# A change to a kernel

A Trainium2 kernel in Tile for eight cores. Each change is traced through the code before it is run; then its result is given, and at the end why.

## The inputs

From the reference program:

~~~python
D_MODEL = 1024
BATCH = 1
SEQ = 256
DEPTH = 1
DEC_BATCH = 1
DEC_SEQ = 512
PAST_LEN = 128
DIFF_HEADS = 4
DIFF_HEAD_DIM = 64
DIFF_WIDTH = DIFF_HEADS * 2 * DIFF_HEAD_DIM
NA_HEADS = 8
NA_HEAD_DIM = 64
NA_WIDTH = NA_HEADS * NA_HEAD_DIM
GRID_W = 64
NA_WIN_ROWS = 8
NA_WIN_COLS = 16
NA_QCB = NA_WIN_COLS
NA_KCB = 2 * NA_WIN_COLS
NA_NCB = GRID_W // NA_QCB
GATE_WIDTH = 2 * D_MODEL
IN_SPLITS = [DIFF_WIDTH, 2 * DIFF_WIDTH, 3 * DIFF_WIDTH, 3 * DIFF_WIDTH + NA_WIDTH, 3 * DIFF_WIDTH + 2 * NA_WIDTH, 3 * DIFF_WIDTH + 3 * NA_WIDTH]
IN_WIDTH = 3 * DIFF_WIDTH + 3 * NA_WIDTH + GATE_WIDTH
T5_BUCKETS = 32
T5_MAX_DIST = 128
Q_BLOCK = 128
N_EXPERTS = 16
EXPERT_FF = 2816
CAPACITY_FACTOR = 2
EPS = 1e-6
kernel_name = "hybrid_diffattn_natten_ec_encoder"
~~~

The reference program's inputs, by name, type and shape, before any split over the cores:

~~~text
x_prompt: bfloat16 [1, 256, 1024]
x_sample: bfloat16 [1, 512, 1024]
norm1_g: bfloat16 [1, 1024]
w_in: bfloat16 [1, 1024, 5120]
diff_q_norm: bfloat16 [1, 64]
diff_k_norm: bfloat16 [1, 64]
lambda_q1: bfloat16 [1, 64]
lambda_k1: bfloat16 [1, 64]
lambda_q2: bfloat16 [1, 64]
lambda_k2: bfloat16 [1, 64]
diff_subln_g: bfloat16 [1, 128]
rel_bias: bfloat16 [32, 4]
na_q_norm: bfloat16 [1, 64]
na_k_norm: bfloat16 [1, 64]
na_rpb: bfloat16 [1, 8, 15, 31]
w_branch_diff: bfloat16 [1, 512, 1024]
w_branch_na: bfloat16 [1, 512, 1024]
w_out: bfloat16 [1, 1024, 1024]
norm2_g: bfloat16 [1, 1024]
w_router: bfloat16 [1, 1024, 16]
w_expert_gate: bfloat16 [1, 16, 1024, 2816]
w_expert_up: bfloat16 [1, 16, 1024, 2816]
w_expert_down: bfloat16 [1, 16, 2816, 1024]
~~~

## The kernel

This version passes the check below. Parts that the changes do not touch are left out, as marked.

~~~python
import numpy as np
import ml_dtypes
import concourse.bass as bass
import concourse.tile as tile
from concourse import mybir
F32 = mybir.dt.float32
BF = mybir.dt.bfloat16
FH = mybir.dt.float16
I32 = mybir.dt.int32
ALU = mybir.AluOpType
ACTF = mybir.ActivationFunctionType
AX = mybir.AxisListType
PSUM = bass.MemoryType.PSUM
ALLG = [list(range(8))]
NEG = -1e30
EPS = 1e-6
NCELL = 37
CELL = 4096
DEPTH = 3
def input_shard_spec():
    al = ("core_a", "core_b", "hbm")
    return {
        "rel_bias": (None, ("core_a", "core_b")),
        "na_rpb": (None, al, None, None),
        "w_expert_gate": (None, al, None, None),
        "w_expert_up": (None, al, None, None),
        "w_expert_down": (None, al, None, None),
    }
def _t5_onehot():
    rel = np.arange(-511, 512)
    n = np.abs(rel)
    nf = np.maximum(n, 1).astype(np.float32)
    lg = np.log(nf / np.float32(8)) / np.float32(np.log(16.0)) * np.float32(8)
    large = np.minimum(8 + lg.astype(np.int32), 15)
    for e, b in ((8, 8), (16, 10), (32, 12), (64, 14)):
        large[n == e] = b
    bucket = np.where(rel > 0, 16, 0) + np.where(n < 8, n, large)
    oh = np.zeros((32, 1024), np.float32)
    oh[bucket, np.arange(1023)] = 1.0
    return oh
def _na_consts():
    oh = np.zeros((15, 80), np.float32)
    for r in range(8):
        for q in range(8):
            oh[q - r + 7, (7 - r) * 8 + q] = 1
    for r in range(4):
        for q in range(4):
            oh[q - r + 7, 64 + (3 - r) * 4 + q] = 1
    m = np.zeros((128, 5, 256), np.float32)
    p = np.arange(128)
    cs = np.clip(np.arange(64) - 8, 0, 48)
    f = np.arange(256)
    for t, (c0, k0) in enumerate(((0, 0), (16, 8), (48, 32))):
        c = c0 + p // 8
        kc = k0 + f // 8
        ok = (kc[None] >= cs[c][:, None]) & (kc[None] < cs[c][:, None] + 16)
        m[:, t] = np.where(ok, 0, NEG)
    for t in range(2):
        c = 32 * t + p // 4
        kc = f // 4
        ok = (kc[None] >= cs[c][:, None]) & (kc[None] < cs[c][:, None] + 16)
        m[:, 3 + t] = np.where(ok, 0, NEG)
    return oh, np.ascontiguousarray(m[::-1]).reshape(128, 1280)
def kernel(tc, ins, outs):
    nc = tc.nc
    bf = ml_dtypes.bfloat16
    x_p, x_s = ins["x_prompt"], ins["x_sample"]
    w_in = ins["w_in"]
    oh_t5 = nc.inline_tensor(_t5_onehot().astype(bf), name="c_t5")
    na_oh, na_mask = _na_consts()
    c_naoh = nc.inline_tensor(na_oh.astype(bf), name="c_naoh")
    c_mask = nc.inline_tensor(na_mask.astype(bf), name="c_mask")
    iota = np.full((128, 96), -1, np.float32)
    iota[:32, :32] = np.arange(32)
    iota[32:96, 32:] = np.arange(64)
    iota2 = np.where(iota >= 0, 2 * iota - 511, 2000)
    eye = np.eye(128, dtype=np.float32)
    c_h = nc.inline_tensor(np.concatenate([eye, eye[::-1], iota, iota2], 1).astype(np.float16), name="c_h")
    c_one = nc.inline_tensor(np.ones((3, 128), np.float32).astype(bf), name="c_one")
    core = np.zeros((8, 128, 4), np.float32)
    sel = np.zeros((8, 48, 4, 96), np.float32)
    for c in range(8):
        a, b = np.arange(32), np.arange(64)
        low = np.zeros(128, np.int32)
        low[:32] = 511 - ((a % 4) * 64 + 8 * c + a // 4)
        low[32:96] = 511 - ((b % 8) * 64 + 8 * c + b // 8)
        core[c, :, 0] = low.view(np.float32)
        core[c, :, 1] = 1 - c % 2
        core[c, :, 2] = c % 2
        for j in range(2):
            for p in range(3):
                sel[c, p * 16 + 2 * c + j, 2 * j, :32] = 1
                sel[c, p * 16 + 2 * c + j, 2 * j + 1, 32:] = 1
    c_core = nc.inline_tensor(core, name="c_core")
    c_sel = nc.inline_tensor(sel.reshape(8, 48, 384).astype(bf), name="c_sel")
    pid = nc.partition_id()
    t5_d = nc.dram_tensor("t5_d", [1024], BF)
    na_d = nc.dram_tensor("na_d", [8, 63, 8], BF)
    na4_d = nc.dram_tensor("na4_d", [4, 127, 4], BF)
    from contextlib import ExitStack
    ctx = ExitStack()
    with ctx:
        ctx.enter_context(nc.allow_low_precision(reason="16-bit operands feed the PE"))
        ctx.enter_context(nc.allow_non_contiguous_dma(reason="small vectors and head slices"))
        X = ctx.enter_context(tc.tile_pool(name="mem", bufs=1, reuse_waits="tile"))
        PS = ctx.enter_context(tc.tile_pool(name="ps", bufs=1, space=PSUM))
        uid = [0]
        def T(shape, dt, name, off):
            uid[0] += 1
            return X.tile(shape, dt, name=f"{name}_{uid[0]}", offset=off)
        def nbytes(shape, dt):
            n = 4 if dt in (F32, I32) else 2
            for s in shape[1:]:
                n *= s
            return (n + 31) // 32 * 32
        class Bump:
            def __init__(self, start, end):
                self.o, self.end = start, end
            def __call__(self, shape, dt, name):
                t = T(shape, dt, name, self.take(nbytes(shape, dt)))
                return t
            def take(self, n):
                o = self.o
                self.o += (n + 31) // 32 * 32
                assert self.o <= self.end, (self.o, self.end)
                return o
        def pa(shape, dt=F32):
            return PS.tile(shape, dt, tag="pa", name="pa", bufs=3)
        def pb(shape, dt=F32):
            return PS.tile(shape, dt, tag="pb", name="pb", bufs=2)
        def pc(shape, dt=F32):
            return PS.tile(shape, dt, tag="pc", name="pc", bufs=3)
        S = [i * CELL for i in range(NCELL)]
        F = Bump(NCELL * CELL, 208 * 1024)
        cst = F([128, 448], FH, "cst")
        idb = F([128, 128], BF, "idb")
        onesblk = F([128, 128], F32, "onesblk")
        onesbf = F([128, 128], BF, "onesbf")
        junkv = T([128, 1024], BF, "junkv", S[9] + 2048)
        one3 = F([3, 128], BF, "one3")
        corec = F([128, 4], F32, "corec")
        g1 = F([128, 8], BF, "g1")
        g1f = F([128, 3, 8], F32, "g1f")
        gq = F([128, 2], BF, "gq")
        gqf = F([128, 2], F32, "gqf")
        gsub = F([128, 1], BF, "gsub")
# ... lines 147 to 200 left out
        mask = T([128, 5, 256], BF, "mask", o_he1)
        nc.gpsimd.memset(rpb[:], 0.0)
        nc.gpsimd.memset(onesblk[:], 0.0)
        nc.gpsimd.memset(onesblk[0:64, 0:64], 1.0 / 64)
        nc.gpsimd.memset(onesblk[64:128, 64:128], 1.0 / 64)
        nc.gpsimd.memset(onesbf[:], 1.0)
        nc.gpsimd.memset(epst[:], EPS)
        nc.gpsimd.memset(nhalf[:], -0.5)
        nc.scalar.activation(lsum[:, 0:1], epst[:], ACTF.Ln)
        nc.scalar.dma_start(out=cst[:], in_=c_h[:, :])
        nc.gpsimd.dma_start(out=g1[:], in_=ins["norm1_g"][0].rearrange("(k p) -> p k", p=128))
        for t in (1, 2):
            for i in range(2):
                nc.sync.dma_start(out=xt3[t][:, i, :], in_=xsrc[t][:, :, i, :])
        nc.scalar.dma_start(out=rpb[:, 48:79], in_=ins["na_rpb"][0, 0])
        for h in range(2):
            for j in range(2):
                nc.sync.dma_start(out=wqk[:, :, h, j, :], in_=wj[:, :, 3 * h + j, bass.ds(pid * 64, 64)])
        nc.scalar.dma_start(out=naoh[:], in_=c_naoh[:, :])
        nc.scalar.dma_start(out=t5c[:], in_=ins["rel_bias"][:, :])
        nc.scalar.dma_start(out=t5oh[:], in_=oh_t5[:, :])
        for t in (0,):
            for i in range(2):
                nc.sync.dma_start(out=xt3[t][:, i, :], in_=xsrc[t][:, :, i, :])
        nc.sync.dma_start(out=wraw[:, :, 256:384], in_=wv[:, :, bass.ds((pid // 2) * 128 + 1024, 128)])
        nc.sync.dma_start(out=wraw[:, :, 384:448], in_=wj[:, :, 5, bass.ds(pid * 64, 64)])
        nc.sync.dma_start(out=wraw[:, :, 448:704], in_=wv[:, :, bass.ds(pid * 256 + 3072, 256)])
        nc.gpsimd.dma_start(out=corec[:], in_=c_core[bass.ds(pid, 1), :, :].rearrange("a p o -> (a p) o"))
        nc.gpsimd.dma_start(out=one3[:], in_=c_one[:, :])
        for i, (a, b) in enumerate((("diff_q_norm", "na_q_norm"), ("diff_k_norm", "na_k_norm"))):
            nc.gpsimd.dma_start(out=gq[0:64, i : i + 1], in_=ins[a][0].unsqueeze(1))
            nc.gpsimd.dma_start(out=gq[64:128, i : i + 1], in_=ins[b][0].unsqueeze(1))
        for i, a in enumerate(("lambda_q1", "lambda_k1", "lambda_q2", "lambda_k2")):
            nc.gpsimd.dma_start(out=lamv[:, i, :], in_=ins[a][0:1, :].broadcast_to([128, 64]))
        m_ld = nc.sync.dma_start(out=mask[:], in_=c_mask[:, :].rearrange("p (t f) -> p t f", t=5))
        chain = []
        paced_last = []
        chain += [m_ld] * DEPTH
        def paced(out, in_):
            if paced_last:
                with tc.issue_after(paced_last[-1]):
                    d = nc.sync.dma_start(out=out, in_=in_)
            else:
                d = nc.sync.dma_start(out=out, in_=in_)
            paced_last.append(d.ins)
            if len(chain) >= DEPTH:
                tc.add_manual_dep(
# ... lines 248 to 250 left out
            chain.append(d)
        wgt = {}
        loads = []
        for e in range(2):
            for u in range(11):
                loads += [("gate", e, u), ("up", e, u)]
            loads += [("down", e, i) for i in range(12)]
        def load(idx):
            nm, e, i = loads[idx]
            cell = S[idx % NCELL]
            if nm == "down":
                q, f0 = i // 3, 8 * (i % 3)
                n = min(8, 22 - f0)
                t = T([128, n, 256], BF, "wd", cell)
                src = ins["w_expert_down"][0, e, f0 * 128 : (f0 + n) * 128, q * 256 : (q + 1) * 256].rearrange("(f p) c -> p f c", p=128)
            else:
                t = T([128, 8, 256], BF, "wg", cell)
                src = ins["w_expert_" + nm][0, e].rearrange("(k p) c -> p k c", p=128)[:, :, i * 256 : (i + 1) * 256]
            paced(t[:], src)
            wgt[nm, e, i] = t
        nc.vector.tensor_copy(out=idb[:], in_=idh)
        nc.vector.tensor_copy(out=g1f[:, 0, :], in_=g1[:])
# ... lines 273 to 285 left out
        def bias_rows():
            pn = pb([127, 80])
            nc.tensor.matmul(pn[:], lhsT=rpb[:], rhs=naoh[:], start=True, stop=True)
            nc.vector.tensor_copy(out=nar[:], in_=pn[:])
# ... lines 290 to 297 left out
            for h in range(2):
                pt = pb([1, 512])
                nc.tensor.matmul(pt[:], lhsT=t5c[:], rhs=t5oh[:, h * 512 : (h + 1) * 512], start=True, stop=True)
                nc.scalar.copy(out=t5row[:, h * 512 : (h + 1) * 512], in_=pt[:])
            nc.scalar.dma_start(out=t5_d[:].unsqueeze(0), in_=t5row[:])
        def transpose_x(t):
            pt = pc([128, 8, 128], BF)
            for k in range(8):
                nc.tensor.transpose(pt[:, k, :], x_tok[t][:, k * 128 : (k + 1) * 128], idb[:])
            if t in (3, 4, 0):
                nc.vector.tensor_copy(out=xT[:, :, t * 128 : (t + 1) * 128], in_=pt[:])
            else:
                nc.scalar.copy(out=xT[:, :, t * 128 : (t + 1) * 128], in_=pt[:])
        def warm(rhs, n, pool=None):
            lhs = idh if rhs.shape[0] == 128 else idh[0 : rhs.shape[0], 0:128]
            pw = (pool or pb)([128, 512])
            m = rhs.shape[1]
            for _ in range(n):
                nc.tensor.matmul(pw[:, 0:m], lhsT=lhs, rhs=rhs, start=True, stop=True)
# ... lines 317 to 334 left out
        for t in (0, 1):
            nc.vector.scalar_tensor_tensor(
                out=junkv[:], in0=x_tok[t], scalar=1.0, in1=x_tok[t], op0=ALU.mult, op1=ALU.mult, accum_out=ssx[:, t : t + 1]
            )
        nc.gpsimd.tensor_tensor(
            out=whi[:, :, 256:384], in0=wraw[:, :, 256:384], in1=g1f[:, 0, :].unsqueeze(2).broadcast_to([128, 8, 128]), op=ALU.mult,
        )
        for j in range(2):
            nc.gpsimd.tensor_scalar(out=g1f[:, 1 + j, :], in0=g1f[:, 0, :], scalar1=corec[:, 1 + j : 2 + j], scalar2=None, op0=ALU.mult)
            nc.gpsimd.tensor_tensor(
                out=whi[:, :, 384 + 64 * j : 448 + 64 * j], in0=wraw[:, :, 384:448],
                in1=g1f[:, 1 + j, :].unsqueeze(2).broadcast_to([128, 8, 64]), op=ALU.mult,
            )
        nc.vector.tensor_scalar(out=msx[:], in0=ssx[:], scalar1=1.0 / 1024, scalar2=EPS, op0=ALU.mult, op1=ALU.add)
        nc.vector.tensor_scalar(out=st[:, 0, :], in0=msx[:], scalar1=EPS, scalar2=None, op0=ALU.mult)
        nc.gpsimd.tensor_tensor(out=st[:, 1, :], in0=msx[:], in1=nhalf[:, 0:6], op=ALU.pow)
        rx = st[:, 1, :]
        rowt = []
        for w in range(2):
# ... lines 354 to 359 left out
            for t in range(6):
                nc.tensor.transpose(pt[:, t * 128 : (t + 1) * 128], p3[:, t, :], idb[:])
            row = T([3, 768], BF, "row", o_SMr - 1568 if w else o_ye + 2048)
            nc.vector.tensor_copy(out=row[:], in_=pt[:])
            rowt.append(row)
        rowe, rowr = rowt
        HB = Bump(o_hR, o_hR + 16384)
# ... lines 367 to 379 left out
        for t, sh in enumerate((0, -8, -16)):
            nc.gpsimd.dma_start(out=nB[:, t, :], in_=bass.AP(na_d, (sh + 16) * 8, [[8, 16], [504, 8], [1, 256]]))
        for t in range(2):
            nc.gpsimd.dma_start(out=nB[:, 3 + t, :], in_=bass.AP(na4_d, (32 - 32 * t) * 4, [[4, 32], [508, 4], [1, 256]]))
        nc.scalar.dma_start(out=tB[:], in_=bass.AP(t5_d, 0, [[1, 16], [64, 8], [1, 560]]))
        last_b = nc.scalar.dma_start(out=tBp[:], in_=bass.AP(t5_d, 256, [[1, 32], [64, 4], [1, 288]]))
        nc.gpsimd.tensor_tensor(out=nB[:], in0=nB[:], in1=mask[:], op=ALU.add)
        nc.sync.dma_start(out=xo[0:32, :], in_=x_p[0].rearrange("(r c) d -> c r d", c=64)[bass.ds(pid * 8, 8)])
        nc.sync.dma_start(out=xo[32:96, :], in_=x_s[0].rearrange("(r c) d -> c r d", c=64)[bass.ds(pid * 8, 8)])
        nc.sync.dma_start(out=g2b[:], in_=ins["norm2_g"][0:1, :].broadcast_to([96, 1024]))
        nc.gpsimd.dma_start(out=gsub[:], in_=ins["diff_subln_g"][0].unsqueeze(1))
        nc.gpsimd.dma_start(out=wr[:], in_=ins["w_router"][0].rearrange("(k p) e -> p k e", p=128))
        nc.gpsimd.dma_start(out=selt[:], in_=c_sel[bass.ds(pid, 1), :, :].rearrange("a p (t f) -> (a p) t f", t=4))
        nc.vector.tensor_copy(out=gqf[:], in_=gq[:])
        nc.vector.tensor_scalar(out=gqf[:, 0:1], in0=gqf[:, 0:1], scalar1=0.125, scalar2=None, op0=ALU.mult)
        nc.vector.tensor_scalar(out=gsf[:], in0=gsub[:], scalar1=0.8, scalar2=None, op0=ALU.mult)
        nc.gpsimd.tensor_tensor(out=lprod[:], in0=lamv[:, 0::2, :], in1=lamv[:, 1::2, :], op=ALU.mult)
        nc.vector.tensor_reduce(out=lsum[:], in_=lprod[:], axis=AX.X, op=ALU.add)
        for w, nm in ((wbd, "w_branch_diff"), (wbn, "w_branch_na")):
# ... lines 399 to 406 left out
        for k in range(0, 8, 4):
            nc.gpsimd.tensor_tensor(
                out=whg[:, k : k + 4, :], in0=wraw[:, k : k + 4, 448:704],
                in1=g1f[:, 0, k : k + 4].unsqueeze(2).broadcast_to([128, 4, 256]), op=ALU.mult,
# ... lines 411 to 417 left out
        def project(dst, g, a, b):
            for i, (wt, k) in enumerate([(wt, k) for wt in (whi, wlo) for k in range(8)]):
                nc.tensor.matmul(
                    dst, lhsT=wt[:, k, g * 128 : (g + 1) * 128], rhs=xT[:, k, a:b], start=(i == 0), stop=(i == 15),
                )
        def sums(dst, src, a, b):
            nc.tensor.matmul(dst, lhsT=onesblk[:], rhs=src, start=True, stop=False)
            nc.tensor.matmul(dst, lhsT=one3[:], rhs=rowe[:, a:b], start=False, stop=True)
        def vproj(ti):
            pv = pb([128, 256])
            for k in range(8):
                nc.tensor.matmul(pv[:], lhsT=xT[:, k, ti * 128 : (ti + 1) * 128], rhs=whi[:, k, 256:512], start=(k == 0), stop=(k == 7))
            return lambda: nc.vector.tensor_scalar(out=vv[:, ti, :], in0=pv[:], scalar1=rx[:, ti : ti + 1], scalar2=None, op0=ALU.mult)
        def rstd(i):
            return nc.scalar.activation(rs[:, i, :], rs[:, i, :], ACTF.Exp, scale=-0.5)
        def scaled(i):
            if i < 2:
# ... lines 435 to 437 left out
                parts = [(i, slice(256, 768), qf[:, i, :])]
            else:
                parts = []
                for g in range(2):
                    c2 = slice(g * 256, (g + 1) * 256)
                    nc.vector.scalar_tensor_tensor(
                        out=qf[:, i, c2], in0=pq[i][:, c2], scalar=gqf[:, g : g + 1], in1=rs[:, i, c2], op0=ALU.mult, op1=ALU.mult
                    )
                    parts.append((g, slice(0, 256), qf[:, i, c2]))
            for g, cs, f in parts:
                if g == 1:
                    nc.scalar.copy(out=hk[:, cs], in_=f)
                    nc.vector.tensor_tensor(out=lk[:, cs], in0=f, in1=hk[:, cs], op=ALU.subtract)
                else:
                    for h, r in enumerate(halves):
                        nc.scalar.copy(out=hq[h][r, cs], in_=f[r])
                        nc.vector.tensor_tensor(out=lq[h][r, cs], in0=f[r], in1=hq[h][r, cs], op=ALU.subtract)
        ET = mybir.EngineType
        with tc.manual_schedule(engines={ET.PE}):
            for g in range(2):
                pq[g] = pa([128, 512])
                project(pq[g][:], g, 256, 768)
                nc.scalar.activation(sq[:, g, :], pq[g][:], ACTF.Square)
            pq[2] = pa([128, 512])
            project(pq[2][:, 0:256], 0, 0, 256)
            pr1 = pb([128, 4])
            for i in range(3):
                t0 = 320 + 128 * i
                nc.tensor.matmul(pr1[:, i : i + 1], lhsT=rowr[:, t0 : t0 + 128], rhs=one3[:, 0:1], start=True, stop=True)
            nc.vector.tensor_copy(out=rxp[:, 0:3], in_=pr1[:, 0:3])
            rxb = T([128, 768], F32, "rxb", o_he1 + 2560)
# ... lines 469 to 478 left out
            o1 = nc.scalar.activation(rs[:, 1, :], pss[1][:], ACTF.Ln)
            with tc.issue_after(o1.ins):
                rstd(0)
                o2 = rstd(1)
# ... lines 483 to 487 left out
            for g in range(2):
                sums(pss[2][:, g * 256 : (g + 1) * 256], sq[:, 2, g * 256 : (g + 1) * 256], 0, 256)
            with tc.issue_after(o2.ins):
                o3 = nc.scalar.activation(rs[:, 2, :], pss[2][:], ACTF.Ln)
            with tc.issue_after(o3.ins):
                rstd(2)
                nc.scalar.activation(lsum[:], lsum[:], ACTF.Exp)
            vproj(3)()
            scaled(2)
        def vodd(i):
            t0 = 320 + 128 * i
            pv = pb([128, 128])
            for k in range(8):
                nc.tensor.matmul(pv[:], lhsT=xT[:, k, t0 : t0 + 128], rhs=whi[:, k, 384:512], start=(k == 0), stop=(k == 7))
            return lambda: nc.vector.tensor_scalar(out=vo[:, i, :], in0=pv[:], scalar1=rxp[:, i : i + 1], scalar2=None, op0=ALU.mult)
        gS = T([128, 8, 2, 96], FH, "gS", S[23])
        AB = Bump(o_work, S[29])
# ... lines 505 to 514 left out
        for i in range(4):
            units.append(dict(
                rows=dl, q=256 + 128 * i, k=(256, 768), dst=pT_s[:, :, i * 128 : (i + 1) * 128],
                bias=tB[:, 48 - 16 * i : 560 - 16 * i].rearrange("p (r c) -> p c r", r=8), pv="ds" if i == 3 else None,
            ))
        jobs = [(256 + 128 * j, 256 + 8 * k0, bi, k0) for j, (k0, bi) in enumerate(((0, 0), (8, 1), (24, 1), (32, 2)))]
        ns = []
        for q0, k0, bi, kk in jobs:
            if kk in (8, 24):
                vt = [vo[:, (kk - 8) // 16, :], vo[:, (kk - 8) // 16 + 1, :]]
            else:
                vt = [vv[:, 2 + kk // 16, 128:256], vv[:, 3 + kk // 16, 128:256]]
            ns.append(dict(rows=nl, q=q0, k=(k0, k0 + 256), bias=nB[:, bi, :], vt=vt, pv="n"))
# ... lines 528 to 531 left out
        for i in range(2):
            dp.append(dict(
                rows=dl, q=128 * i, k=(0, 256), dst=pT_p[:, :, i * 128 : (i + 1) * 128],
                bias=tBp[:, 32 - 32 * i : 288 - 32 * i].rearrange("p (r c) -> p c r", r=4), pv="dp" if i == 1 else None,
            ))
        units = [units[0], units[1], ns[0], units[2], ns[1], units[3], ns[2], dp[0], ns[3], dp[1], npr[0], npr[1]]
        def scores(u, i):
            n = u["k"][1] - u["k"][0]
            sc = pa([128, 512])
            r, ks, qs = u["rows"], slice(*u["k"]), slice(u["q"], u["q"] + 128)
            nc.tensor.matmul(sc[:, 0:n], lhsT=flip, rhs=u["bias"], start=True, stop=False)
            nc.tensor.matmul(sc[:, 0:n], lhsT=hq[r][:, qs], rhs=hk[:, ks], start=False, stop=False)
            nc.tensor.matmul(sc[:, 0:n], lhsT=lq[r][:, qs], rhs=hk[:, ks], start=False, stop=False)
            nc.tensor.matmul(sc[:, 0:n], lhsT=hq[r][:, qs], rhs=lk[:, ks], start=False, stop=True)
            u["sc"], u["n"] = sc, n
        def expo(u, i):
            n, sc = u["n"], u["sc"]
            nm = T([128, 1], F32, "nm", o_nm[i % 4])
            den = T([128, 1], F32, "den", o_den[i % 4])
            pr = T([128, 512], FH, "pr", o_pr[i % 4])
            nc.vector.tensor_reduce(out=nm[:], in_=sc[:, 0:n], axis=AX.X, op=ALU.max, negate=True)
            nc.scalar.activation(pr[:, 0:n], sc[:, 0:n], ACTF.Exp, bias=nm[:], accum_out=den[:])
            u["pr"], u["den"] = pr, den
        def norm(u, i):
            n, pr, den = u["n"], u["pr"], u["den"]
            nc.vector.reciprocal(out=den[:], in_=den[:])
            nc.vector.tensor_scalar(out=pr[:, 0:n], in0=pr[:, 0:n], scalar1=den[:], scalar2=None, op0=ALU.mult)
        def transp(u, i):
            n, pr = u["n"], u["pr"]
            pt = pb([128, 4, 128], FH)
            for j in range(n // 128):
                nc.tensor.transpose(pt[:, j, :], pr[:, j * 128 : (j + 1) * 128], idh)
            u["pt"] = pt
        def copy_pt(u, i):
            n, pt = u["n"], u["pt"]
            if "dst" in u:
                dst = u["dst"]
            else:
                pTn = T([128, 2, 128], FH, "pTn", o_pTn[i % 4])
                dst = pTn[:]
            if i % 2:
                nc.vector.tensor_copy(out=dst, in_=pt[:, 0 : n // 128, :])
            else:
                nc.scalar.copy(out=dst, in_=pt[:, 0 : n // 128, :])
            u["pT"] = dst
        def attend(u, i):
            if u["pv"] == "n":
                py = pc([128, 128])
                for j in range(2):
                    nc.tensor.matmul(py[:], lhsT=u["vt"][j], rhs=u["pT"][:, j, :], start=(j == 0), stop=(j == 1))
                q0 = u["q"]
                if q0 < 256:
                    od, o = oS[:, q0 // 32 : q0 // 32 + 4, 1, 0:32], 4
                else:
                    od, o = oS[:, (q0 - 256) // 64 : (q0 - 256) // 64 + 2, 1, 32:96], 2
                u["ev"] = lambda: nc.vector.tensor_copy(out=od, in_=py[:].rearrange("p (o i) -> p o i", o=o))
            elif u["pv"] is not None:
                src, vt0, nt = (pT_s, 2, 4) if u["pv"] == "ds" else (pT_p, 0, 2)
                po = pc([128, 512])
                m = nt * 128
                for j in range(nt):
                    nc.tensor.matmul(po[:, 0:m], lhsT=vv[:, vt0 + j, 0:128], rhs=src[:, j, :], start=(j == 0), stop=(j == nt - 1))
                od = oS[:, :, 0, 0:32] if nt == 2 else oS[:, :, 0, 32:96]
                u["ev"] = lambda: nc.scalar.copy(out=od, in_=po[:, 0:m].rearrange("p (o t) -> p o t", o=8))
        def gate(g, a, b):
            n = b - a
            pg = pa([128, 512])
            for k in range(8):
                nc.tensor.matmul(
                    pg[:, 0:n], lhsT=whg[:, k, g * 128 : (g + 1) * 128], rhs=xT[:, k, a:b], start=(k == 0), stop=(k == 7),
                )
            def ev():
                gt = T([128, 512], F32, "gt", gt0 + 2048 * g)
                nc.vector.tensor_tensor(out=gt[:, 0:n], in0=pg[:, 0:n], in1=rxb[:, a:b], op=ALU.mult)
                dst = gS[:, :, g, 0:32] if a == 0 else gS[:, :, g, 32:96]
                return nc.scalar.activation(dst, gt[:, 0:n].rearrange("p (o t) -> p o t", o=8), ACTF.Tanh, scale=0.5)
            return ev
# ... lines 609 to 613 left out
        fev = {}
        with tc.manual_schedule(engines={ET.PE, ET.DVE, ET.Activation}):
            late = []
            for i in range(nu + 3):
# ... lines 618 to 644 left out
            for g in range(2):
                last_t = late[2 + g]()
        with tc.issue_after(last_t.ins):
            nc.scalar.activation(lsum[:, 0:1], epst[:], ACTF.Ln)
        load(17)
        def fl(t):
            return t[:].rearrange("p a b c -> p (a b c)") if len(t.shape) == 4 else t[:].rearrange("p a b -> p (a b)")
        A2A = dict(rearrange="R p (S f) -> S p (R f)", sizes={"f": 192})
        AG = dict(repeat="R p f -> S p R f")
        with tc.collective(replica_groups=ALLG, shared_outs=[fl(oR), fl(gR)], sems=2) as cc:
            s0, s1 = cc.sems
            i0 = cc.remote_dma_broadcast_einops(fl(oR), fl(oS), remote_sem=s0, **A2A)
            cc.wait_inc(s0, i0, acquire=[fl(oR)])
            i1 = cc.remote_dma_broadcast_einops(fl(gR), fl(gS), remote_sem=s1, **A2A)
            cc.wait_inc(s1, i1, acquire=[fl(gR)])
            chain += [cc.triggers[0]] * DEPTH
        load(18)
        chain += [last_t] * DEPTH
        for i in range(19, 27):
            load(i)
        M = Bump(o_he0, o_he0 + 4224 + 6144 + 1600 + 3072 + 4096)
# ... lines 666 to 674 left out
        nc.vector.tensor_tensor(out=yN[:], in0=oR[:, 0::2, 1, :], in1=oR[:, 1::2, 1, :], op=ALU.add)
        pss_ = pb([128, 384])
        nc.tensor.matmul(pss_[:], lhsT=onesbf[:], rhs=asq[:].rearrange("p a b -> p (a b)"), start=True, stop=True)
        rsaf = rsa[:].rearrange("p a b -> p (a b)")
# ... lines 679 to 682 left out
        for h in range(2):
            bn = pa([128, 4, 96])
            bns.append(bn)
            for c in range(4):
# ... lines 687 to 710 left out
        xg = M([96, 1024], F32, "xg")
        warm(yD[:].rearrange("p a b -> p (a b)"), 7, pa)
        px = [pb([96, 512]), pb([96, 512])]
        for kh in range(2):
            for h in range(2):
                for k in range(4 * kh, 4 * kh + 4):
                    tp = nc.tensor.matmul(px[h][:], lhsT=mT[:, k, :], rhs=wo[:, k, h * 512 : (h + 1) * 512], start=(k == 0), stop=(k == 7))
        with tc.issue_after(tp.ins):
            warm(mT[:, 0:5, :].rearrange("p a b -> p (a b)"), 8, pa)
        for h in range(2):
            hc = slice(h * 512, (h + 1) * 512)
# ... lines 722 to 724 left out
        for h in range(2):
            hc = slice(h * 512, (h + 1) * 512)
            (nc.gpsimd, nc.vector)[h].tensor_tensor(out=xg[:, hc], in0=x2[:, hc], in1=g2b[:, hc], op=ALU.mult)
        nc.vector.tensor_scalar(out=ms2[:], in0=ss2[:, 0:1], scalar1=ss2[:, 1:2], scalar2=EPS, op0=ALU.add, op1=ALU.add)
        nc.gpsimd.tensor_tensor(out=rs2[:], in0=ms2[:], in1=nhalf[0:96, 0:1], op=ALU.pow)
        nc.vector.tensor_scalar(out=hS[:, 0:512], in0=xg[:, 0:512], scalar1=rs2[:], scalar2=None, op0=ALU.mult)
        nc.scalar.activation(hS[:, 512:1024], xg[:, 512:1024], ACTF.Copy, scale=rs2[:])
        hR = T([96, 2, 8, 512], FH, "hR", o_hR)
        hT = M([128, 8, 96], FH, "hT")
        for h in range(2):
# ... lines 735 to 737 left out
            if h == 0:
                nc.scalar.copy(out=hT[:, 0:4, :], in_=pt[:])
            else:
                nc.vector.tensor_copy(out=hT[:, 4:8, :], in_=pt[:])
        pl = pa([96, 16])
        for k in range(8):
            tl = nc.tensor.matmul(pl[:], lhsT=hT[:, k, :], rhs=wr[:, k, :], start=(k == 0), stop=(k == 7))
        with tc.issue_after(tl.ins):
            warm(hT[:, 0:5, :].rearrange("p a b -> p (a b)"), 4)
        nm = sm2([96, 1], F32, "nm2")
        den = sm2([96, 1], F32, "den2")
        aff = sm2([96, 16], F32, "aff")
        key = sm2([96, 16], F32, "key")
        kr1 = sm2([96, 16], F32, "kr1")
        k3 = sm2([96, 3, 16], BF, "k3")
        nc.vector.tensor_reduce(out=nm[:], in_=pl[:], axis=AX.X, op=ALU.max, negate=True)
        last_x = nc.scalar.activation(aff[:], pl[:], ACTF.Exp, bias=nm[:], accum_out=den[:])
        with tc.issue_after(last_x.ins):
            nc.scalar.activation(ss2[:, 0:1], nhalf[0:96, 0:1], ACTF.Silu)
        nc.vector.reciprocal(out=den[:], in_=den[:])
        nc.vector.tensor_scalar(out=aff[:], in0=aff[:], scalar1=den[:], scalar2=1e-30, op0=ALU.mult, op1=ALU.max)
        nc.vector.tensor_scalar(out=key[:].bitcast(I32), in0=aff[:].bitcast(I32), scalar1=-512, scalar2=None, op0=ALU.bitwise_and)
        nc.vector.tensor_scalar(
            out=key[:].bitcast(I32), in0=key[:].bitcast(I32), scalar1=corec[0:96, 0:1].bitcast(I32), scalar2=None, op0=ALU.bitwise_or
        )
        nc.vector.tensor_copy(out=k3[:, 0, :], in_=key[:])
        nc.vector.tensor_tensor(out=kr1[:], in0=key[:], in1=k3[:, 0, :], op=ALU.subtract)
        nc.vector.tensor_copy(out=k3[:, 1, :], in_=kr1[:])
        nc.vector.tensor_tensor(out=k3[:, 2, :], in0=kr1[:], in1=k3[:, 1, :], op=ALU.subtract)
        pk = pa([48, 96], BF)
        tk = nc.tensor.transpose(pk[:], k3[:].rearrange("p a b -> p (a b)"), idb[0:96, 0:96])
        with tc.issue_after(tk.ins):
            warm(hT[:, 0:5, :].rearrange("p a b -> p (a b)"), 3)
        nc.vector.tensor_copy(out=kS[:], in_=pk[:])
        with tc.collective(replica_groups=ALLG, shared_outs=[hR[:], kR[:]], sems=3) as cc:
            s0, s1, s2 = cc.sems
            i0 = cc.remote_dma_broadcast_einops(hR[:, 0, :, :], hS[:, 0:512], remote_sem=s0, **AG)
            i1 = cc.remote_dma_broadcast_einops(kR[:], kS[:], remote_sem=s1, **AG)
            cc.wait_inc(s1, i1, acquire=[kR[:]])
            i2 = cc.remote_dma_broadcast_einops(hR[:, 1, :, :], hS[:, 512:1024], remote_sem=s2, **AG)
            cc.wait_inc(s0, i0, acquire=[hR[:, 0, :, :]])
            cc.wait_inc(s2, i2, acquire=[hR[:, 1, :, :]])
            chain += [cc.triggers[0]] * DEPTH
        for i in range(27, 28):
            load(i)
        chain += [cc.triggers[1]] * DEPTH
        for i in range(28, 29):
            load(i)
        for i in range(29, 37):
            load(i)
        with tc.manual_schedule(engines={ET.PE}):
            pkc = pb([96, 8, 2])
            for r in range(8):
                nc.tensor.matmul(pkc[:, r, :], lhsT=kR[:, r, :], rhs=selt[:, 0::2, 0], start=True, stop=True)
            rows = []
            for j in range(2):
                pr = pa([96, 512])
                nc.tensor.matmul(pr[:, 256:512], lhsT=selt[:, 2 * j + 1, :], rhs=kR[:, 4:8, 32:96], start=True, stop=True)
                nc.tensor.matmul(pr[:, 0:256], lhsT=selt[:, 2 * j + 1, :], rhs=kR[:, 0:4, 32:96], start=True, stop=False)
                nc.tensor.matmul(pr[:, 0:256], lhsT=selt[:, 2 * j, :], rhs=kR[:, :, 0:32], start=False, stop=True)
                rows.append(pr)
            sm3 = Bump(o_small, o_small + 1024)
            kc = sm3([96, 8, 2], F32, "kc")
            nkc = sm3([96, 8, 2], F32, "nkc")
            nc.vector.tensor_copy(out=kc[:], in_=pkc[:])
            nc.vector.tensor_scalar(out=nkc[:], in0=kc[:], scalar1=-1.0, scalar2=None, op0=ALU.mult)
            rank = sm3([96, 8, 2], F32, "rank")
            OH = T([96, 8, 2, 96], FH, "OH", o_he1)
            GW = T([96, 8, 2, 96], BF, "GW", o_he1 + 3072)
            for r in range(8):
                for j in range(2):
                    if (r * 2 + j) % 8 in (0, 3, 5):
                        jv = T([96, 512], BF, "jv", o_ye)
                        nc.vector.tensor_scalar(
                            out=jv[:], in0=rows[j][:], scalar1=kc[:, r, j : j + 1], scalar2=None, op0=ALU.is_gt, op1=ALU.add,
                            accum_out=rank[:, r, j : j + 1],
                        )
                        io = iot
                    else:
                        ja = T([96, 512], BF, "ja", o_ye + 1024)
                        nc.scalar.activation(ja[:], rows[j][:], ACTF.Sign, bias=nkc[:, r, j : j + 1], accum_out=rank[:, r, j : j + 1])
                        io = iot2
                    (nc.gpsimd if r % 2 and j else nc.vector).tensor_scalar(out=OH[:, r, j, :], in0=io, scalar1=rank[:, r, j : j + 1], scalar2=None, op0=ALU.is_equal)
            xe = T([128, 8, 192], FH, "xe", o_gR)
            px6 = [pc([128, 2, 192]) for _ in range(3)] + [pb([128, 2, 192]) for _ in range(2)] + [pa([128, 2, 192])]
            def pick(k, r):
                nc.tensor.matmul(
                    px6[k % 6][:, k // 6, :], lhsT=hR[:, k // 4, r, (k % 4) * 128 : (k % 4 + 1) * 128],
                    rhs=OH[:, r, :, :].rearrange("p a b -> p (a b)"), start=(r == 0), stop=(r == 7),
                )
            for r in range(8):
                for k in range(6):
                    pick(k, r)
            for k in (6, 7):
                for r in range(8):
                    pick(k, r)
        for i in range(2, 8):
            if i % 2 == 0:
                nc.vector.tensor_copy(out=xe[:, i % 6 :: 6, :] if i > 5 else xe[:, i, :], in_=px6[i % 6][:] if i > 5 else px6[i][:, 0, :])
            else:
                nc.scalar.copy(out=xe[:, i % 6 :: 6, :] if i > 5 else xe[:, i, :], in_=px6[i % 6][:] if i > 5 else px6[i][:, 0, :])
        nc.gpsimd.tensor_tensor(
            out=GW[:].rearrange("p a b c -> p (a b) c"), in0=OH[:].rearrange("p a b c -> p (a b) c"),
            in1=kc[:].rearrange("p a b -> p (a b)").unsqueeze(2).broadcast_to([96, 16, 96]), op=ALU.mult,
        )
        SM = T([96, 8, 2, 96], BF, "SM", o_oR)
        SMr = T([96, 8, 2, 96], BF, "SMr", o_SMr)
        def scatter_mats():
            for j in range(2):
                pt = pb([96, 8, 96], BF)
                for r in range(8):
                    nc.tensor.transpose(pt[:, r, :], GW[:, r, j, :], idb[0:96, 0:96])
                nc.vector.tensor_copy(out=SM[:, :, j, :], in_=pt[:])
            with tc.collective(replica_groups=ALLG, shared_outs=[fl(SMr)], sems=1) as cc:
                (rv,) = cc.sems
                inc = cc.remote_dma_broadcast_einops(fl(SMr), fl(SM), remote_sem=rv, **A2A)
                cc.wait_inc(rv, inc, acquire=[fl(SMr)])
        for i in range(37, 68):
            load(i)
        yeR = [T([96, 4, 8, 256], BF, "yeR", o_hR), T([96, 4, 8, 256], BF, "yeR", S[0])]
        fS = T([96, 4, 256], BF, "fS", o_hS)
        fR = T([96, 4, 8, 256], BF, "fR", S[4])
        o0 = outs[0][0].rearrange("(r R c) d -> c r R d", R=8, c=8)
        o1 = outs[1][0].rearrange("(r R c) d -> c r R d", R=8, c=8)
        for e in range(2):
            he = T([128, 22, 96], BF, "he", (o_he0, o_he1)[e])
            for u in range(11):
                pg = pa([128, 2, 2, 96])
                for f in range(2):
                    for w, nm_ in enumerate(("gate", "up")):
                        for k in range(8):
                            nc.tensor.matmul(
                                pg[:, w, f, :], lhsT=wgt[nm_, e, u][:, k, f * 128 : (f + 1) * 128],
                                rhs=xe[:, k, e * 96 : (e + 1) * 96], start=(k == 0), stop=(k == 7),
                            )
                sl = T([128, 2, 96], F32, "sl", o_sl + 800 * (u % 2))
                nc.scalar.activation(sl[:], pg[:, 0, :, :], ACTF.Silu)
                nc.vector.tensor_tensor(out=he[:, 2 * u : 2 * u + 2, :], in0=sl[:], in1=pg[:, 1, :, :], op=ALU.mult)
                if e == 0 and u == 2:
                    scatter_mats()
            ye = T([96, 4, 256], BF, "ye", o_ye + 2048 * e)
            yT = {}
            def down(q):
                py = pb([128, 2, 96])
                for c in range(2):
                    for f in range(22):
                        nc.tensor.matmul(
                            py[:, c, :], lhsT=wgt["down", e, 3 * q + f // 8][:, f % 8, c * 128 : (c + 1) * 128], rhs=he[:, f, :],
                            start=(f == 0), stop=(f == 21),
                        )
                yT[q] = T([128, 2, 96], BF, "yT", o_yT + 384 * (q % 2))
                nc.vector.tensor_copy(out=yT[q][:], in_=py[:])
            def turn(q):
                pt = pc([96, 256], BF)
                for c in range(2):
                    nc.tensor.transpose(pt[:, c * 128 : (c + 1) * 128], yT[q][:, c, :], idb[:])
                nc.scalar.copy(out=ye[:, q, :], in_=pt[:])
            def combine(q):
                acc = pc([96, 256])
                for r in range(8):
                    nc.tensor.matmul(acc[:], lhsT=SMr[:, r, e, :], rhs=yeR[e][:, q, r, :], start=(r == 0), stop=(r == 7))
                qs = slice(q * 256, (q + 1) * 256)
                nc.vector.tensor_tensor(out=x2[:, qs] if e == 0 else fS[:, q, :], in0=acc[:], in1=x2[:, qs], op=ALU.add)
            def send(dst, src, q):
                inc = cc.remote_dma_broadcast_einops(dst[:, q, :, :], src[:, q, :], remote_sem=cc.sems[nsem], **AG)
                cc.wait_inc(cc.sems[nsem], inc, acquire=[dst[:, q, :, :]])
            nsem = 0
            if e == 0:
                with tc.collective(replica_groups=ALLG, shared_outs=[yeR[e][:]], sems=4) as cc:
                    for q in range(4):
                        down(q)
                        if q > 0:
                            turn(q - 1)
                            send(yeR[e], ye, q - 1)
                            nsem += 1
                    turn(3)
                    send(yeR[e], ye, 3)
            else:
                with tc.collective(replica_groups=ALLG, shared_outs=[yeR[e][:], fR[:]], sems=8) as cc, tc.manual_schedule(engines={ET.PE}):
                    for step in ("d0", "d1", "t0", "d2", "t1", "d3", "t2", "c0", "t3", "c1", "c2", "c3"):
                        q = int(step[1])
                        if step[0] == "d":
                            down(q)
                            continue
                        if step[0] == "t":
                            turn(q)
                            send(yeR[e], ye, q)
                        else:
                            combine(q)
                            send(fR, fS, q)
                        nsem += 1
            if e == 0:
                for q in range(4):
                    combine(q)
        for q in range(4):
            qs = slice(q * 256, (q + 1) * 256)
            nc.sync.dma_start(out=o0[:, :, :, qs], in_=fR[0:32, q, :, :])
            nc.scalar.dma_start(out=o1[:, :, :, qs], in_=fR[32:96, q, :, :])
~~~

## The check

Each version is built for the chip and then run in the instruction-level simulator with its race detector on. The run must end, and the outputs must be finite and agree with the reference within bounds. A version can fail by a data race, a semaphore race, a deadlock, NaN or inf, wrong values, a read of memory that it has not written, or a refusal by the build. The simulator fills memory that was never written with NaN and refuses most reads of bytes that still belong to an earlier tile. Tile gives a tile its slot at its first write; tiles of one tag take their slots in the order in which the code first writes them, while other ready work may be reordered; a deadlock over slots is found when the kernel is built.

## Change 1, to the kernel above

~~~diff
--- before.py
+++ after.py
@@ -3,6 +3,8 @@
 import concourse.bass as bass
 import concourse.tile as tile
 from concourse import mybir
+from concourse.libnrt import ArmIdentity
+from concourse.replica_groups import get_dma_mask_from_physical
 F32 = mybir.dt.float32
 BF = mybir.dt.bfloat16
 FH = mybir.dt.float16
@@ -887,6 +889,13 @@
                         )
                 yT[q] = T([128, 2, 96], BF, "yT", o_yT + 384 * (q % 2))
                 nc.vector.tensor_copy(out=yT[q][:], in_=py[:])
+            def stream(q):
+                py = pb([96, 256])
+                for f in range(22):
+                    nc.tensor.matmul(
+                        py[:], lhsT=he[:, f, :], rhs=wgt["down", e, 3 * q + f // 8][:, f % 8, :], start=(f == 0), stop=(f == 21),
+                    )
+                nc.vector.tensor_copy(out=ye[:, q, :], in_=py[:])
             def turn(q):
                 pt = pc([96, 256], BF)
                 for c in range(2):
@@ -913,19 +922,41 @@
                     turn(3)
                     send(yeR[e], ye, 3)
             else:
-                with tc.collective(replica_groups=ALLG, shared_outs=[yeR[e][:], fR[:]], sems=8) as cc, tc.manual_schedule(engines={ET.PE}):
-                    for step in ("d0", "d1", "t0", "d2", "t1", "d3", "t2", "c0", "t3", "c1", "c2", "c3"):
-                        q = int(step[1])
-                        if step[0] == "d":
-                            down(q)
-                            continue
-                        if step[0] == "t":
-                            turn(q)
-                            send(yeR[e], ye, q)
-                        else:
-                            combine(q)
-                            send(fR, fS, q)
-                        nsem += 1
+                with tc.collective(replica_groups=ALLG, shared_outs=[yeR[e][:], fR[:]], sems=8) as cc:
+                    with tc.manual_schedule(engines={ET.PE}):
+                        for step in ("d0", "d1", "t0", "d2", "t1", "c0", "t2", "c1", "d3", "c2", "c3"):
+                            q = int(step[1])
+                            if step == "d3":
+                                stream(q)
+                                send(yeR[e], ye, q)
+                                nsem += 1
+                            elif step[0] == "d":
+                                down(q)
+                            elif step[0] == "t":
+                                turn(q)
+                                send(yeR[e], ye, q)
+                                nsem += 1
+                            else:
+                                combine(q)
+                                nc.scalar.copy(out=fR[:, q, 0, :], in_=fS[:, q, :])
+                    for arm in tc.SwitchCoreId([ET.Pool], n=128):
+                        rank = arm.logical % 8
+                        base = arm.logical - rank
+                        chip = {a.logical: a for a in (ArmIdentity(int(arm) // 8 * 8 + c, n=128) for c in range(8))}
+                        for q in range(4):
+                            if rank:
+                                to = chip[base].pa
+                                cc.remote_dma(
+                                    fR[:, q, rank, :], fS[:, q, :], remote_sem=cc.sems[4 + q], pid=to.pnc, routing_id=to.rid,
+                                    dma_engine_mask=get_dma_mask_from_physical(arm.pa.phys, to.phys),
+                                )
+                            else:
+                                inc = sum(
+                                    get_dma_mask_from_physical(chip[base + r].pa.phys, arm.pa.phys).bit_count() for r in range(1, 8)
+                                )
+                                if q == 0:
+                                    cc.wait_entry_barrier(synchronizes=[fR[:]])
+                                cc.wait_inc(cc.sems[4 + q], inc, acquire=[fR[:, q, 1:8, :]])
             if e == 0:
                 for q in range(4):
                     combine(q)
~~~

### Trace

1. Hunks in order.
 - Imports: `ArmIdentity` and `get_dma_mask_from_physical` are added. No buffer is touched.
 - `stream(q)`: a new path for one quarter of the down projection. It uses a `pb` PSUM tile `[96, 256]` F32, reads `he` and `wgt["down", e, 3q..3q+2]`, and writes `ye[:, q, :]`.
 - Expert 1 step list: was `d0 d1 t0 d2 t1 d3 t2 c0 t3 c1 c2 c3`; now `d0 d1 t0 d2 t1 c0 t2 c1 d3 c2 c3`. `t3` is gone, and `d3` calls `stream` and `send`.
 - After `combine(q)`, `send(fR, fS, q)` is replaced by `nc.scalar.copy(out=fR[:, q, 0, :], in_=fS[:, q, :])`.
 - A `tc.SwitchCoreId` loop on Pool is added: ranks 1 to 7 issue `cc.remote_dma` into `fR[:, q, rank, :]`, and rank 0 waits on `cc.sems[4 + q]`.

2. Shapes of `stream`. The matmul computes `lhsT.T @ rhs`. `he[:, f, :]` is `[128, 96]` and `wgt[...][:, f % 8, :]` is `[128, 256]`, so the result is `[96, 256]`: tokens by columns. For q=3 the indices are 9 + f//8: f=0 gives 9, f=10 gives tile 10 row 2, f=21 gives tile 11 row 5. The third tile has n = min(8, 22-16) = 6 rows, so row 5 exists. The old path made `[128 columns, 96]` and transposed it; the new one lands directly in the layout of `ye`. The values match apart from one fewer bf16 rounding. Output is 1024 bytes per partition, inside one 2 KiB bank. One group per bank, start at f=0, stop at f=21: legal.

3. Does PE order starve a pool? `pb` has two slots: d0, d1, d2, then d3's stream. Each is emptied by a vector copy that needs no later PE work. `pc` has three: t0, t1, c0, t2, c1, c2, c3, emptied by scalar or vector. `yT` alternates by q%2: d2 reuses d0's place, and t0 stands ahead of d2 on PE. t1 and t2 read slots 1 and 0 with no d3 overwriting slot 1. No cycle is found.

4. Can a combine precede its data? c0 stands after t1, and its `yeR` quarter 0 was sent at t0. c1 stands after t2, quarter 1 sent at t1. c2 follows d3, and quarter 2 was sent at t2. c3 needs quarter 3, sent just after `stream(3)`. Every send a combine needs lies earlier in the code on every core, so cores do not wait on each other in a ring.

5. Semaphore numbering: `nsem` is 0 at t0, 1 at t1, 2 at t2, 3 at d3. Combines no longer use it. The final transfers use `cc.sems[4 + q]`, that is 4 to 7, and `sems=8`. No number is shared between two transfers.

6. Is the count that rank 0 expects right? It sums the `bit_count()` of the engine masks for senders 1 to 7, and each sender passes the same mask function with the same source and destination. That fits one increment per participating engine. The implementation of `remote_dma` is not printed, and the Trainium skill does not say how a masked remote DMA increments its target. Nothing printed contradicts the sum.

7. Where does sender r write? `fR[:, q, rank, :]` on `chip[base].pa`, rank 0 of the same group of eight. For core 5: rank 5, base 0, target core 0, row 5. For core 7: row 7. Row 0 on core 0 is filled by the scalar copy. So on core 0, rows 0 to 7 of all four quarters are written, 1 locally and 7 remotely, and `acquire=[fR[:, q, 1:8, :]]` covers the remote ones. The old einops gather `R p f -> S p R f` also put sender R at row R, so core 0 agrees with the old result.

8. Could a remote write reach core 0 before its weights in cells 4 to 7 are read? `fR` takes 4·8·256·2 = 16384 bytes, exactly S[4] to S[7]. Loads 41 to 44 sit there: index 41-34 = 7 to 10 in expert 1, that is up u=3 through gate u=5, consumed before the down steps. `fR` remains in `shared_outs`, the sends to `yeR` belong to the same collective, and core 0 names `fR` in `wait_entry_barrier`. In addition a sender's `fS` depends on core 0's `yeR` contribution, which follows core 0's whole gate/up phase. That order closes the suspicion.

9. What do cores 1 to 7 hold in `fR`? The writers now are: (a) the scalar copy, row 0 only, on every core; (b) `remote_dma`, whose destination is always `chip[base]`, hence core 0. Take core 1, q=0: row 0 receives its own `fS`; rows 1 to 7 receive nothing. In the old code `send(fR, fS, q)` broadcast to all eight and each core waited for its whole quarter. That broadcast and its four waits are gone and no equivalent exists for ranks 1 to 7.

10. Who reads those rows? The closing lines are unchanged: `nc.sync.dma_start(out=o0[:, :, :, qs], in_=fR[0:32, q, :, :])` and `nc.scalar.dma_start(out=o1[:, :, :, qs], in_=fR[32:96, q, :, :])`. They stand outside the `SwitchCoreId` loop and after the `for e` loop, with no branch on core. So core 1 reads rows 0 to 7 of each quarter: 7·256·2 = 3584 bytes per partition per quarter that were never written under the name `fR`. What lies there physically is from gate/up weights 41 to 44. The simulator refuses most reads of bytes that still belong to an earlier tile, and row 0's copy covers only 512 of 4096 bytes.

11. Could the missing rows be harmless because only core 0's result is compared? The printed text does not say which core's output counts, and the design suggests core 0. Even so the read itself executes on cores 1 to 7, so a comparison limited to core 0 would not remove it. If the read were tolerated there, weights would go out as outputs: wrong values only if those cores are compared.

12. The remaining new accesses. The scalar copy moves `[96, 256]` bf16 SBUF to SBUF, legal on ScalarE. Name `rank` shadows the earlier tile, but that tile has no later use. `inc` in the arm is an integer used at once. The remote DMAs read `fS[:, q, :]`, written by the vector add in `combine(q)`; the dependency is Tile's, and `fS` is not rewritten afterwards. No crossbar transpose is in the printed tail, so the remote-write hang condition does not arise.

13. Weighing. `stream`, the reordering, the semaphore numbers and core 0's gather hold up. The first fault met is certain on each schedule for seven of eight cores: the output DMAs read rows 1 to 7 of `fR` that nothing wrote there. It would show as a refused read of an earlier tile's bytes, before any comparison. The main doubt is whether the check's simulator applies that rule to those cores and whether their outputs matter. The forecast is a failure by reading unwritten `fR`.

Verdict before the run: it reads memory that it has not written, or goes out of bounds (chance of passing: 36 in 100).

### Result

The version read memory that it had not written, or went out of bounds.

~~~text
concourse.bass_interp.WorkerFailure: Worker process crashed during simulation: 2 (exit code 1), 3 (exit code 1), 4 (exit code 1), 5 (exit code 1), 6 (exit code 1), 7 (exit code 1), 8 (exit code 1)
Worker 2 raised RuntimeError: Attempt to read data for sbuf tensor fR_241_1402 (id: 246) accessed memory that's potentially conflicting with
- wg_211_1345 (line 112, id: 216)
(The other workers' errors are in this exception's `raised`, and on stderr.)
~~~

## Trying a fix

Steps 9 and 10 found this: workers 2 to 8 are the seven nonzero ranks, and fR_241_1402 still holds wg_211_1345's bytes in rows 1 to 7. The output DMAs belong in the rank 0 arm, because only that core receives the gather.

~~~diff
--- before.py
+++ after.py
@@ -958,9 +958,8 @@
                                     cc.wait_entry_barrier(synchronizes=[fR[:]])
                                 cc.wait_inc(cc.sems[4 + q], inc, acquire=[fR[:, q, 1:8, :]])
+                                qs = slice(q * 256, (q + 1) * 256)
+                                nc.gpsimd.dma_start(out=o0[:, :, :, qs], in_=fR[0:32, q, :, :])
+                                nc.gpsimd.dma_start(out=o1[:, :, :, qs], in_=fR[32:96, q, :, :])
             if e == 0:
                 for q in range(4):
                     combine(q)
-        for q in range(4):
-            qs = slice(q * 256, (q + 1) * 256)
-            nc.sync.dma_start(out=o0[:, :, :, qs], in_=fR[0:32, q, :, :])
-            nc.scalar.dma_start(out=o1[:, :, :, qs], in_=fR[32:96, q, :, :])
~~~

Ranks 1 to 7 no longer read fR, and rank 0 reads each quarter after its own arm's count. The DMAs issue from Pool, the one engine of the switch. The risks are that the check wants outputs from the other cores, which now write none, and that the expected count or a DMA inside an arm is wrong. The gather to rank 0 suggests one output core, which makes passing somewhat more likely than not. Chance of passing: 62 in 100.

The patched version passed the check.

The run confirms that gating the output DMAs to rank 0 clears the refused read, and that the check takes no output from ranks 1 to 7; the patched version was not run on a chip. The patch cures the fault and keeps the gather and `stream`. It gives up the split of the output DMAs over the sync and scalar queues: both now issue from Pool. The copy into row 0 of `fR` still runs, unread, on ranks 1 to 7.

## Why change 1 failed

The rule is the check's: the simulator refuses most reads of bytes that still belong to an earlier tile, and it refused this one. Before the change, the four sends of `fS` gave every core all eight rows of each quarter, and each send's `acquire=[dst[:, q, :, :]]` held that core's output DMAs until they had landed.

By the code, a chip running the failing version would emit stale weights on ranks 1 to 7, with rank 0 complete (not run).

The trace in hindsight. Steps 9 and 10 decided it.

Step 2 is false in "apart from one fewer bf16 rounding". `yT` is BF, and `pt` and `ye` are BF too, so the old transpose and second copy were exact; both paths round once.

Step 11's doubt is settled: the read is refused on those cores, and the patched version passes although only rank 0 writes outputs. Step 6 rested on an unprinted `remote_dma`; the patched version keeps those lines, so the mask sums hold in the simulator. No second fault was named.

To carry over. When a broadcast to all cores becomes a gather to one, check that every core still writes each byte that an unconditional later read, such as the output DMA, takes from that buffer.
